# A change to a kernel

A Trainium2 kernel in Tile. Each change is traced through the code before it is run; then its result is given, and at the end why.

## The inputs

From the reference program:

~~~python
D_MODEL = 1024
BATCH = 1
SEQ = 512
DEPTH = 2
GRID_W = 64
CTX_LEN = 256
N_MIXERS = 2
N_FNET_LAYERS = (DEPTH + 1) // 2
N_RWKV_LAYERS = DEPTH // 2
N_VRES_LAYERS = N_RWKV_LAYERS - 1
FNET_GROUPS = 4
FNET_GROUP_DIM = D_MODEL // FNET_GROUPS
HEAD_SIZE = 64
N_HEADS = D_MODEL // HEAD_SIZE
D_DECAY_LORA = 64
D_AAA_LORA = 64
D_MV_LORA = 32
D_GATE_LORA = 128
N_DIRS = 2
N_EXPERTS = 16
D_EXPERT = 1024
CAPACITY_FACTOR = 2
NORM_EPS = 1e-6
LNX_EPS = 64e-5
CHUNK = 128
D_MIX = D_MODEL
GMLP_HEADS = 4
GMLP_HEAD_DIM = 64
GMLP_W = GMLP_HEADS * GMLP_HEAD_DIM
SSD_HEADS = 6
SSD_HEAD_DIM = 64
SSD_W = SSD_HEADS * SSD_HEAD_DIM
SSD_GROUPS = 2
SSD_STATE = 64
SSD_CONV = 4
SSD_XBC = SSD_W + 2 * SSD_GROUPS * SSD_STATE
MLA_HEADS = 6
MLA_NOPE = 64
MLA_ROPE = 32
MLA_V = 64
MLA_W = MLA_HEADS * MLA_V
MLA_Q_RANK = 384
MLA_KV_RANK = 256
ROPE_BASE = 10000.0
D_FF = 4 * D_MODEL
EPS = 1e-6
IN_WIDTHS = (2 * GMLP_W, SSD_W, SSD_XBC, SSD_HEADS, MLA_Q_RANK, MLA_KV_RANK, MLA_ROPE)
def setup_inputs(seed=0):
    out = dict(first_inputs(seed))
    for name, value in second_inputs(seed + 1).items():
        if name != "x":
            out[name + "_2"] = value
    return out
def setup_inputs(seed=0):
    import zlib
    import numpy as np
    out = dict(_drawn_inputs(seed))
    spreads = {}
    factors = {'ada_b': 3.055,
     'fnet_bo': 8.0,
     'rw_w1': 3.51,
     'rw_w2': 3.481,
     'rw_lnx_b': 8.0,
     'gmlp_v_norm_g_2': 8.0,
     'gmlp_b_s_2': 8.0,
     'ssd_conv_b_2': 2.832,
     'ssd_norm_g_2': 4.084,
     'mla_q_norm_g_2': 8.0,
     'mla_kv_norm_g_2': 8.0,
     'final_norm_g_2': 2.816}
    for name, (base, spread) in spreads.items():
        noise = np.random.default_rng([zlib.crc32(name.encode()), seed]).standard_normal(out[name].shape)
        drawn = base * np.exp(spread * noise) if base else spread * noise
        out[name] = __import__('jax').numpy.asarray(drawn.astype(out[name].dtype))
    for name, factor in factors.items():
        out[name] = (out[name] * factor).astype(out[name].dtype)
    return out
~~~

## The kernel

This version passes the check below. Parts that the changes do not touch are left out, as marked.

~~~python
import math
from contextlib import ExitStack, contextmanager
import numpy as np
import concourse.bass as bass
import concourse.tile as tile
from concourse import mybir
from concourse._compat import with_exitstack
F32 = mybir.dt.float32
F32R = mybir.dt.float32r
AF = mybir.ActivationFunctionType
ALU = mybir.AluOpType
AX = mybir.AxisListType
P = 128
D = 1024
# ... lines 15 to 28 stand in the diff
    return np.cos(ang) * scale, sin_sign * np.sin(ang) * scale
# ... lines 30 to 39 stand in the diff
    iotac = np.broadcast_to((np.arange(64)[None, :] - 32 * ((np.arange(4) // 2) % 2)[:, None]).reshape(1, 256), (P, 256))
    cx = (p % 64)[:, None]
    cc = (p % 32)[:, None]
    le = (p[:, None] <= p[None, :]).astype(np.float64)
    mbs = (le - 1.0) * 1e30
    out["k_misc"] = np.concatenate([ident, iota64, iotac, cx, cc, le, mbs, mbs.T], axis=1).astype(np.float32)
    t = np.arange(64)
    st = p[:, None] % 64
    masks = [st < t, st <= t, st >= t, st > t]
    reset = np.broadcast_to((np.arange(768) % 64 != 0)[None], (P, 768))
    blk = (p[:, None] // 64 == p[None] // 64)
    heads = (p[:, None] // 64 == np.arange(64)[None])
    out["k_rw"] = np.concatenate([reset] + masks + [blk, heads], axis=1).astype(np.float32)
    half = 16
    inv_freq = np.power(np.float32(10000.0), -np.arange(half, dtype=np.float32) / np.float32(half)).astype(np.float32)
    ang = (np.arange(T, dtype=np.float32)[None, :] * inv_freq[:, None]).astype(np.float32)
    c, s = np.cos(ang), np.sin(ang)
    out["k_rope"] = np.concatenate([np.tile(np.concatenate([c, c]), (4, 1)), np.tile(np.concatenate([-s, s]), (4, 1))], axis=1)
# ... lines 58 to 63 stand in the diff
    def __init__(self, ctx, tc, I):
        self.ctx, self.tc, self.nc, self.I = ctx, tc, tc.nc, I
        self.cp = ctx.enter_context(tc.tile_pool(name="cp", bufs=1))
        self.n = 0
        self.dq = 0
    def nm(self, s):
        self.n += 1
        return f"{s}_{self.n}"
    @contextmanager
    def slab(self, n, kb=2, wr=WR, ws=WS):
        with self.tc.tile_pool(name=self.nm("wp"), bufs=1) as wp, self.tc.tile_pool(name=self.nm("sl"), bufs=n) as sl, \
                self.tc.tile_pool(name=self.nm("ps"), bufs=8, space=bass.MemoryType.PSUM) as ps:
            self.wp, self.sl, self.NU, self.ps, self.wr, self.ws = wp, sl, n, ps, wr, ws
            yield
    def small(self, shape):
        return self.sl.tile(list(shape), F32, name=self.nm("s"), tag="s", bufs=12)
    def u(self, shape=(P, T), dt=F32, name="u"):
        return self.sl.tile(list(shape), dt, name=self.nm(name), tag="u", bufs=self.NU)
    def ur(self, shape=(P, T)):
        return self.u(shape, F32R, "r")
    def bank(self, tag="ps", bufs=8):
        return self.ps.tile([P, 512], F32, name=self.nm("b" + tag), tag=tag, bufs=bufs)
    def wraw(self, ap, k, n):
        t = self.wp.tile([P, k, n], F32, name=self.nm("wr"), tag="wr", bufs=self.wr)
        self.nc.sync.dma_start(t, ap)
        return t
    def wpair(self, shape):
        return [self.wp.tile(shape, F32R, name=self.nm(tag), tag=tag, bufs=self.ws) for tag in ("wh", "wl")]
    def wsplit(self, raw, pool=False):
        nc = self.nc
        hi, lo = self.wpair(list(raw.shape))
        nc.scalar.activation(hi, raw, AF.Copy)
        (nc.gpsimd if pool else nc.vector).tensor_sub(lo, raw, hi.bitcast(F32))
        return hi, lo
    def split(self, hi, lo, src, scale=None):
        nc = self.nc
        if scale is None:
            nc.scalar.activation(hi, src, AF.Copy)
            nc.vector.tensor_sub(lo, src, hi.bitcast(F32))
        else:
            nc.scalar.activation(hi, src, AF.Copy, scale=scale)
            nc.vector.scalar_tensor_tensor(lo, src, scale, hi.bitcast(F32), op0=ALU.mult, op1=ALU.subtract)
    def dense(self, W, n0, n1, moves, evac, K=D):
        kk = K // P
        Wv = W.rearrange("(k p) n -> p k n", p=P)
        for c0 in range(n0, n1, 256):
            c1 = min(c0 + 256, n1)
            js = list(range(0, c1 - c0, P))
            qs = [[self.bank() for _ in moves] for _ in js]
            for k0 in range(0, kk, 4):
                k1 = min(k0 + 4, kk)
                hi, lo = self.wsplit(self.wraw(Wv[:, k0:k1, c0:c1], k1 - k0, c1 - c0))
                for jj, j0 in enumerate(js):
                    j1 = min(j0 + P, c1 - c0)
                    for i, (xs, t) in enumerate(moves):
                        self.mm3(qs[jj][i][:j1 - j0, :t], [(hi[:, k - k0, j0:j1], lo[:, k - k0, j0:j1], xs[k][0], xs[k][1]) for k in range(k0, k1)],
                                 start=k0 == 0, stop=k1 == kk)
            for jj, j0 in enumerate(js):
                m = min(P, c1 - c0 - j0)
                for i, (xs, t) in enumerate(moves):
                    evac(i, (c0 + j0 - n0) // P, qs[jj][i][:m, :t], m)
    def mm3(self, q, parts, start=True, stop=True):
        nc = self.nc
        n = len(parts)
        for k, (wh, wl, xh, xl) in enumerate(parts):
            nc.tensor.matmul(q, wh, xh, start=start and k == 0, stop=False)
            nc.tensor.matmul(q, wh, xl, start=False, stop=False)
            nc.tensor.matmul(q, wl, xh, start=False, stop=stop and k == n - 1)
    def setup(self):
        nc, I, cp = self.nc, self.I, self.cp
        m = cp.tile([P, 450 + 3 * P], F32, name="misc")
# ... lines 135 to 138 left out
        self.ones = cp.tile([P, P], F32, name="ones")
        nc.vector.memset(self.ones, 1.0)
        self.router = []
        for i in range(2):
            r = cp.tile([P, KD, 16], F32, name=f"router{i}")
            nc.sync.dma_start(r, I["moe_router"][i].rearrange("(k p) e -> p k e", p=P))
            self.router.append(r)
        self.sel = cp.tile([16, 2, P], F32, name="sel")
        nc.sync.dma_start(self.sel, I["k_sel"].rearrange("e (j p) -> e j p", p=P))
        self.eps = cp.tile([P, 1], F32, name="eps")
        nc.vector.memset(self.eps, 1e-6)
        self.eps12 = cp.tile([P, 1], F32, name="eps12")
        nc.vector.memset(self.eps12, 1e-12)
        groups = [
            [("c", 8), ("c_ctx", 8), ("norm_g", 32), ("fnet_bo", 8), ("final_g", 8)],
            [("ada_b", 96), ("norm_mix_g_2", 16), ("norm_mlp_g_2", 16)],
            [("final_norm_g_2", 8), ("ssd_norm_g_2", 6), ("gmlp_v_norm_g_2", 4), ("mla_q_norm_g_2", 6),
             ("mla_kv_norm_g_2", 4), ("ssd_conv_w_2", 40), ("ssd_conv_b_2", 10)],
            [("rw_mix", 48), ("rw_w0", 16), ("rw_a0", 16), ("rw_kk", 8), ("rw_ka", 8), ("rw_rk", 8), ("rw_lnx_w", 8), ("rw_lnx_b", 8)],
        ]
        self.V = {}
        for gi, g in enumerate(groups):
            g = [e for e in g if e[0] in I]
            rows = sum(r for _, r in g)
            raw = self.u([P, P])
            o = 0
            for name, r in g:
                a = I[name]
                fl = a if len(a.shape) == 1 else a.rearrange({2: "a b -> (a b)", 3: "a b c -> (a b c)"}[len(a.shape)])
                nc.sync.dma_start(raw[o:o + r], fl.rearrange("(r p) -> r p", p=P))
                o += r
            q = self.bank()
            nc.tensor.transpose(q[:, :rows], raw[:rows], self.ident[:rows, :rows])
            col = cp.tile([P, rows], F32, name=f"vcol{gi}")
            nc.vector.tensor_copy(col, q[:, :rows])
            o = 0
            for name, r in g:
                self.V[name] = col[:, o:o + r]
                o += r
    def transpose_in(self, src, t, dst):
        nc = self.nc
        for a in range(t // P):
            for b in range(2):
                r = self.u()
                nc.sync.dma_start(r, src[a * P:(a + 1) * P, b * 512:(b + 1) * 512])
                q = self.bank()
                for k in range(4):
                    nc.tensor.transpose(q[:, k * P:(k + 1) * P], r[:, k * P:(k + 1) * P], self.ident)
                nc.scalar.activation(dst[:, 4 * b:4 * b + 4, a * P:(a + 1) * P], q.rearrange("p (k t) -> p k t", k=4), AF.Copy)
    def ada_prep(self):
        nc = self.nc
        cc = self.cp.tile([P, KD, 4], F32R, name="c4")
        s = self.u([P, KD, 2])
        nc.scalar.activation(s[:, :, 0], self.V["c"], AF.Silu)
        nc.scalar.activation(s[:, :, 1], self.V["c_ctx"], AF.Silu)
# ... lines 194 to 196 left out
        self.ada = [[None] * 6 for _ in range(2)]
    def ada_cols(self, layer, js):
        nc = self.nc
        Wv = self.I["ada_w"][layer].rearrange("(k p) n -> p k n", p=P)
        for j in js:
            row = [self.u([4, 512]) for _ in range(2)]
            for h in range(2):
                q = self.bank()
                for kp in range(4):
                    c0 = j * D + h * 512
                    hi, lo = self.wsplit(self.wraw(Wv[:, 2 * kp:2 * kp + 2, c0:c0 + 512], 2, 512))
                    for k2 in range(2):
                        k = 2 * kp + k2
                        nc.tensor.matmul(q[:4], self.c4[:, k], hi[:, k2], start=k == 0, stop=False)
                        nc.tensor.matmul(q[:4], self.c4[:, k], lo[:, k2], start=False, stop=k == KD - 1)
                nc.scalar.activation(row[h], q[:4], AF.Copy)
            q = self.bank()
            for k in range(KD):
                nc.tensor.transpose(q[:, 4 * k:4 * k + 4], row[k // 4][:, k % 4 * P:(k % 4 + 1) * P], self.ident[:4, :4])
            a4 = self.u([P, KD, 4])
            nc.vector.tensor_copy(a4, q[:, :32].rearrange("p (k c) -> p k c", c=4))
            r = self.cp.tile([P, KD, 2], F32, name=self.nm("ada"))
            nc.vector.tensor_add(r, a4[:, :, 0:2], a4[:, :, 2:4])
            b = self.V["ada_b"][:, layer * 48 + j * 8:layer * 48 + j * 8 + 8]
            nc.vector.tensor_add(r, r, b[:, :, None].to_broadcast([P, KD, 2]))
            self.ada[layer][j] = r
    def mod_vec(self, layer, which, s):
        nc = self.nc
        sc = self.ada[layer][3 * which + 1][:, :, s]
        sh = self.ada[layer][3 * which][:, :, s]
        g = self.V["norm_g"][:, (layer * 2 + which) * 8:(layer * 2 + which) * 8 + 8]
        A = self.cp.tile([P, KD], F32, name=self.nm("modA"))
        nc.vector.tensor_scalar_add(A, sc, 1.0)
        nc.vector.tensor_mul(A, A, g)
        B = self.cp.tile([P, KD], F32, name=self.nm("modB"))
        nc.vector.tensor_copy(B, sh)
        return A, B
    def rs(self, q, dim, t=T):
        nc = self.nc
        r = self.u()[:, :t]
        nc.scalar.activation(r, q, AF.Ln, bias=self.eps, scale=1.0 / dim)
        nc.scalar.activation(r, r, AF.Exp, scale=-0.5)
        return r
    def rsqrt(self, x, pool):
        nc = self.nc
        I32 = mybir.dt.int32
        y, w = [pool.tile(list(x.shape), F32, name=self.nm("nr"), tag="nr", bufs=4) for _ in range(2)]
        nc.vector.tensor_scalar(y.bitcast(I32), x.bitcast(I32), 1, None, op0=ALU.logical_shift_right)
        nc.vector.tensor_scalar(y.bitcast(I32), y.bitcast(I32), -1, 0x5F3759DF, op0=ALU.mult, op1=ALU.add)
        for i in range(4):
            nc.vector.tensor_mul(w, y, y)
            nc.vector.tensor_mul(w, w, x)
            nc.vector.tensor_scalar(w, w, -0.5, 1.5, op0=ALU.mult, op1=ALU.add)
            nc.vector.tensor_mul(x if i == 3 else y, y, w)
    def rstd(self, x, t):
        nc = self.nc
        q = self.bank()
        for k in range(KD):
            s = self.u()
            nc.scalar.activation(s[:, :t], x[:, k], AF.Square)
            nc.tensor.matmul(q[:, :t], self.ones, s[:, :t], start=k == 0, stop=k == KD - 1)
        return self.rs(q[:, :t], D, t)
    def modulate(self, x, t, A, B):
        nc = self.nc
        r = self.rstd(x, t)
        for k in range(KD):
            h = self.u()[:, :t]
            nc.vector.tensor_mul(h, x[:, k], r)
            nc.scalar.activation(h, h, AF.Identity, bias=B[:, k:k + 1], scale=A[:, k:k + 1])
# ... lines 266 to 319 stand in the diff
        cap = 2 * t // 16
        A, B = self.mod_vec(layer, 1, s)
        R = self.router[layer]
        hx = [[[self.ur() for _ in range(2)] for _ in range(nt)] for _ in range(2)]
        ql = self.bank()
        qt = None
        for k, h in self.modulate(x, t, A, B):
            nc.tensor.matmul(ql[:16, :t], R[:, k], h, start=k == 0, stop=k == KD - 1)
            if k % 4 == 0:
                qt = [self.bank() for _ in range(nt)]
            for a in range(nt):
                nc.tensor.transpose(qt[a][:, k % 4 * P:(k % 4 + 1) * P], h[:, a * P:(a + 1) * P], self.ident)
            if k % 4 == 3:
                for a in range(nt):
                    self.split(hx[0][a][k // 4], hx[1][a][k // 4], qt[a])
        lT = self.u([16, T])[:, :t]
        nc.scalar.activation(lT, ql[:16, :t], AF.Copy)
        lg = self.bank()
        for a in range(nt):
            nc.tensor.transpose(lg[:, 16 * a:16 * a + 16], lT[:, a * P:(a + 1) * P], self.ident[:16, :16])
        lv = lg[:, :16 * nt].rearrange("p (a e) -> p a e", e=16)
        st = self.small([P, 2, nt])
        mx, sm = st[:, 0], st[:, 1]
        nc.vector.tensor_reduce(mx, lv, axis=AX.X, op=ALU.max)
        aff = self.small([P, nt, 16])
        nc.vector.tensor_sub(aff, lv, mx[:, :, None].to_broadcast([P, nt, 16]))
        nc.scalar.activation(aff, aff, AF.Exp)
        nc.vector.tensor_reduce(sm, aff, axis=AX.X, op=ALU.add)
        nc.vector.reciprocal(sm, sm)
        nc.vector.tensor_mul(aff, aff, sm[:, :, None].to_broadcast([P, nt, 16]))
        q = self.bank()
        for a in range(nt):
# ... lines 352 to 354 left out
        for r in range(cap // 8):
            m8 = self.small([16, 8])
            nc.vector.max(m8, cur)
            nxt = self.u([16, T])[:, :t]
            nc.vector.match_replace(nxt, m8, cur, -1.0)
            cur = nxt
        mask = self.u([16, T])[:, :t]
        nc.vector.tensor_scalar(mask, cur, 0.0, None, op0=ALU.is_lt)
        slot, one = self.u([16, t]), self.u([16, t])
        nc.gpsimd.memset(one, 1.0)
        nc.vector.tensor_tensor_scan(slot, one, mask, 0.0, op0=ALU.mult, op1=ALU.add)
        nc.vector.tensor_mul(slot, slot, mask)
        nc.vector.tensor_scalar_add(slot, slot, -1.0)
        q = self.bank()
        for a in range(nt):
            nc.tensor.transpose(q[:, 16 * a:16 * a + 16], slot[:, a * P:(a + 1) * P], self.ident[:16, :16])
# ... lines 371 to 381 stand in the diff
        wg, wu, wd = I["moe_wg"][layer], I["moe_wu"][layer], I["moe_wd"][layer]
        M = P if two else 64
        XS, GT, YX, YC, HT = {}, {}, {}, {}, {}
        self.nsplit = 0
        def onehot(g):
            out = []
            for src, io in ((X, self.iota64[:, None, :].to_broadcast([P, 4, 64])),) + \
                    (((C, self.iotac.rearrange("p (e c) -> p e c", e=4)),) if two else ()):
                o = []
                sv = src["slotT"][:, :, 4 * g:4 * g + 4]
                for a in range(0, src["nt"], 2):
                    tl = self.ur([P, 2, 4, 64])
                    for i in range(2):
                        nc.vector.tensor_tensor(tl[:, i], sv[:, a + i, :, None].to_broadcast([P, 4, 64]), io, op=ALU.is_equal)
                        o.append(tl[:, i])
                out.append(o)
# ... lines 398 to 400 left out
        def gather(g, k, oh):
            q = self.bank()
            ks = slice(k % 4 * P, (k % 4 + 1) * P)
            for src, ohm, off in zip((X, C), oh, (0, 256)):
                m = 2 * src["nt"]
                i = 0
                for a in range(src["nt"]):
                    for hl in range(2):
                        nc.tensor.matmul(q[:, off:off + 256], src["hx"][hl][a][k // 4][:, ks], ohm[a].rearrange("p e c -> p (e c)"),
                                         start=i == 0, stop=i == m - 1, skip_group_check=True)
                        i += 1
            qx = q[:, :256].rearrange("p (e c) -> p e c", e=4)
            if not two:
                sh = self.ur([P, 4, 2, 64])
                self.split(sh[:, :, 0], sh[:, :, 1], qx)
                XS[g, k] = sh
                return
            sh, sl = self.pair([P, 4, M])
            qc = q[:, 256:].rearrange("p (e c) -> p e c", e=4)
            for par in range(2):
                for qq, o0 in ((qx, 64 * par), (qc, 64 - 64 * par)):
                    self.split(sh[:, par::2, o0:o0 + 64], sl[:, par::2, o0:o0 + 64], qq[:, par::2])
            XS[g, k] = (sh, sl)
        def gates(g, oh):
            q = self.bank()
            for el in range(4):
                e = 4 * g + el
                for src, ohm, r0 in zip((X, C), oh, (xcol(e), 64 - xcol(e))):
                    for a in range(src["nt"]):
                        nc.tensor.matmul(q[r0:r0 + 64, el:el + 1], ohm[a][:, el].bitcast(F32), src["aff"][:, a, e:e + 1],
                                         start=a == 0, stop=a == src["nt"] - 1, skip_group_check=True)
            gt = self.small([P, 4])
# ... lines 433 to 437 left out
        def work(n):
            for _ in range(min(n, len(jobs))):
                jobs.pop(0)()
        def proj(W, e, hs, ls, after=None):
            qs = [self.bank() for _ in range(2)]
            Wv = W[e].rearrange("(k p) n -> p k n", p=P)
            for k in range(KD):
                raw = self.wraw(Wv[:, k:k + 1], 1, D)
                self.nsplit += 1
                wh, wl = self.wsplit(raw, pool=self.nsplit % self.PSPLIT == 0)
                ops = [(a, wh) for a in hs(k)] + [(a, wl) for a in ls(k)]
                for i, (a, w) in enumerate(ops):
                    for h in range(2):
                        nc.tensor.matmul(qs[h][:a.shape[1]], a, w[:, 0, h * 512:(h + 1) * 512], start=k == 0 and i == 0,
                                         stop=k == KD - 1 and i == len(ops) - 1, skip_group_check=True)
                if after is not None:
                    after(k)
                work(self.JOBS)
            return qs
        def fold(q, r0=0):
            s = self.u()
            o = 64 - r0
            nc.scalar.activation(s[r0:r0 + 64], q[o:o + 64], AF.Copy)
            nc.vector.tensor_add(s[r0:r0 + 64], s[r0:r0 + 64], q[r0:r0 + 64])
            return s
        def ops_of(tl, el):
            if two:
                return [tl[0][:, el], tl[1][:, el]], [tl[0][:, el]]
            return [tl[:, el].rearrange("p a c -> p (a c)")], [tl[:, el, 0]]
        def gate(e):
            g, el = divmod(e, 4)
            qg = proj(wg, e, lambda k: ops_of(XS[g, k], el)[0], lambda k: ops_of(XS[g, k], el)[1])
            hid = [self.u() if two else fold(q) for q in qg]
# ... lines 471 to 473 left out
        def up(e, hid):
# ... lines 475 to 482 left out
            for h in range(2):
                nc.vector.tensor_mul(hid[h][:M], hid[h][:M], qu[h][:M] if two else fold(qu[h])[:M])
            def turn(h):
# ... lines 486 to 489 left out
                if two:
                    HT[e].append(self.pair([P, 4, M]))
# ... lines 492 to 515 left out
        def scatter(src, s, Y, e0, cvec):
# ... lines 517 to 524 left out
            def one(k):
                yh, yl = Y[k // 4]
                ks = slice(k % 4 * P, (k % 4 + 1) * P)
# ... lines 528 to 532 left out
        def add(e):
# ... lines 534 to 551 left out
    def rwkv_project(self, x, c, sc):
        nc, I, V = self.nc, self.I, self.V
# ... lines 554 to 557 left out
        for s, (src, t, o) in enumerate(((c, TC, 0), (x, T, TC))):
            A, B = self.mod_vec(1, 0, 1 - s)
# ... lines 560 to 591 left out
                nc.vector.scalar_tensor_tensor(m, xx[k][:, o:], V["rw_mix"][:, 8 * j + k:8 * j + k + 1], hs[k][:, o:], op0=ALU.mult, op1=ALU.add)
# ... lines 593 to 598 left out
        only = ((TC, T),)
        def lora1(X, raw, parts, func):
            hi, lo = self.wsplit(raw)
            out = u3(F32R), u3(F32R)
            for (o, t), (xs, _) in zip(parts, moves(X, parts)):
                q = self.bank()
                self.mm3(q[:, :t], [(hi[:, k], lo[:, k], xs[k][0], xs[k][1]) for k in range(KD)])
                src = q[:, :t]
                if func is not None:
                    f = self.u([P, T])[:, :t]
                    nc.scalar.activation(f, q[:, :t], func)
                    src = f
                self.split(out[0][:, o:o + t], out[1][:, o:o + t], src)
            return out
        def lora2(W, hid, base, dst):
            raw = self.wraw(W.rearrange("d j n -> (d j) n")[:, None, :], 1, D)
            hi, lo = self.wsplit(raw)
# ... lines 616 to 624 left out
        def stage1(W):
            raw = self.wp.tile([P, KD, P], F32, name=self.nm("wr"), tag="wr", bufs=self.wr)
# ... lines 627 to 632 left out
                nc.vector.scalar_tensor_tensor(m, xx[k][:, o:], V["rw_mix"][:, 8 * j + k:8 * j + k + 1], hs[k][:, o:], op0=ALU.mult, op1=ALU.add)
# ... lines 634 to 643 left out
        def evk(i, n, q, rows):
# ... lines 645 to 648 left out
            if i == 1:
                nc.sync.dma_start(sc["k"][n], kt[n])
                kkv = V["rw_kk"][:, n:n + 1]
                sq, kk = u3(), u3()
# ... lines 653 to 674 left out
        raw = self.wraw(I["rw_g1"][0].rearrange("(k p) n -> p k n", p=P), KD, P)
        hid = lora1(X, raw, only, AF.Sigmoid)
        self.dense(I["rw_g2"][0], 0, D, [([(hid[0][:, TC:], hid[1][:, TC:])], T)], ev("g"), K=P)
    def rwkv_scan(self, sc):
        nc, tc, V, I = self.nc, self.tc, self.V, self.I
# ... lines 680 to 684 left out
        with ExitStack() as es:
            rp = es.enter_context(tc.tile_pool(name="rk", bufs=1))
            self.ps = es.enter_context(tc.tile_pool(name="rkps", bufs=1, space=bass.MemoryType.PSUM))
            def tl(shape, tag, bufs, dt=F32):
# ... lines 689 to 697 left out
            M = rp.tile([112, 32, 32], F32, name="lnM")
# ... lines 699 to 758 left out
            def early(p, rT):
# ... lines 760 to 765 left out
                ks = tl([P, T], "t2", 4)
# ... lines 767 to 885 left out
            def chain(S, before):
# ... lines 887 to 898 left out
                def one(step):
                    cd = (step, 3 - step if step < 4 else 15 - step)
                    qs = [self.bank("ch", CH) for _ in range(2)]
# ... lines 902 to 979 left out
            E = {0: early(0, project(0))}
# ... lines 981 to 990 left out
    def rwkv_out(self, x, sc):
        nc = self.nc
        g1 = self.ada[1][2][:, :, 0]
        H = []
# ... lines 995 to 1013 left out
    def prep2(self):
        nc, I, cp = self.nc, self.I, self.cp
        def bc(name, n, ap):
            tl = cp.tile([P, n], F32, name=name)
# ... lines 1018 to 1030 left out
    def layer2(self, l, x):
        nc, I = self.nc, self.I
        V = self.V
        Win = I["w_in_2"][l]
        mix = [None] * 8
        H = self.xsplit(x, V["norm_mix_g_2"][:, 8 * l:8 * l + 8])
# ... lines 1037 to 1039 left out
        raw = self.wp.tile([P, KD, 70], F32, name=self.nm("wr"), tag="wr", bufs=self.wr)
        for d0, d1, s0 in ((0, 32, 2182), (32, 48, 2198), (48, 64, 2182), (64, 70, 1536)):
            nc.sync.dma_start(raw[:, :, d0:d1], Wv[:, :, s0:s0 + d1 - d0])
        hi, lo = self.wsplit(raw)
# ... lines 1044 to 1061 left out
        H = self.xsplit(x, gm)
# ... lines 1063 to 1065 left out
        for part in range(4):
            F = []
# ... lines 1068 to 1079 left out
    def xsplit(self, x, g):
        H = []
# ... lines 1082 to 1085 left out
    def mla(self, l, mv, r, Win, krope, cosT, sinT, mix):
        nc, I, V = self.nc, self.I, self.V
        out = {}
        for name, n0, nt in (("q", 1542, 3), ("kv", 1926, 2)):
# ... lines 1090 to 1092 left out
            def ev(i, n, q, rows, nt=nt, C=C, qq=qq, g=g):
                c = self.u()
                nc.vector.tensor_mul(c, q, r)
                sq = self.u()
# ... lines 1097 to 1113 left out
        for h in range(6):
            if h % 2 == 0:
                raw = self.wraw(Wq[:, :, 96 * h:96 * h + 192], 3, 192).rearrange("p k (h n) -> p k h n", h=2)
# ... lines 1117 to 1121 left out
            hi, lo = qh[:, :, h % 2], ql[:, :, h % 2]
            q = self.bank()
            self.mm3(q, [(hi[:, k], lo[:, k], Cq[k][0], Cq[k][1]) for k in range(3)])
            qT, qs = self.u(), self.u()
# ... lines 1126 to 1130 left out
            hi, lo = kh[:, :, hs], kl[:, :, hs]
# ... lines 1132 to 1169 left out
    def ssd(self, l, mv, r, Win, sm, mix):
        nc, I, V = self.nc, self.I, self.V
        cp = self.cp
# ... lines 1173 to 1193 left out
        def sm46(name):
            return cp.tile([P, 4, 6], F32, name=name, tag=name, bufs=1)
# ... lines 1196 to 1201 left out
        nc.scalar.activation(e, e, AF.Exp, scale=-1.0)
# ... lines 1203 to 1234 left out
        for g in range(2):
            q = self.bank()
            gr = slice(64 * g, 64 * g + 64)
            for c in range(4):
                cs = slice(c * P, (c + 1) * P)
# ... lines 1240 to 1260 left out
        for i in range(3):
            qy = self.bank()
            for hh in range(2):
# ... lines 1264 to 1266 left out
                o = slice(64 * hh, 64 * hh + 64)
# ... lines 1268 to 1274 left out
                for c in range(4):
                    cs = slice(c * P, (c + 1) * P)
                    nc.vector.scalar_tensor_tensor(w[:, cs], q[:, cs], acol[:, c, h:h + 1], self.mbs, op0=ALU.subtract, op1=ALU.add)
                nc.scalar.activation(w, w, AF.Exp)
                for c in range(4):
                    cs = slice(c * P, (c + 1) * P)
                    nc.vector.scalar_tensor_tensor(w[:, cs], w[:, cs], dt[:, c, h:h + 1], cbt[g][:, cs], op0=ALU.mult, op1=ALU.mult)
                for c in range(4):
                    cs = slice(c * P, (c + 1) * P)
                    nc.tensor.matmul(qy[o, cs], xt[c][:, 64 * h:64 * h + 64], w[:, cs], start=True, stop=c == 0, skip_group_check=True)
                    if c:
                        nc.tensor.matmul(qy[o, cs], hp[c - 1][gr, h % 3], cs_[gr, cs], start=False, stop=True, skip_group_check=True)
            y = self.u()
            nc.vector.scalar_tensor_tensor(y, xb[i], self.dsk[:, l, i:i + 1], qy, op0=ALU.mult, op1=ALU.add)
            nc.vector.tensor_mul(y, y, zs[i])
            s = self.u()
            nc.scalar.activation(s, y, AF.Square)
            yt.append(y)
# ... lines 1293 to 1299 left out
        gn = V["ssd_norm_g_2"][:, 3 * l:3 * l + 3]
        rr = [self.rs(q0, 192), self.rs(q1, 192)]
        for i, a, b, g in ((0, 0, 128, 0), (1, 0, 64, 0), (1, 64, 128, 1), (2, 0, 128, 1)):
            nc.vector.scalar_tensor_tensor(yt[i][a:b], yt[i][a:b], gn[a:b, i:i + 1], rr[g][a:b], op0=ALU.mult, op1=ALU.mult)
        for i in range(3):
            mix[2 + i] = self.pair()
            self.split(mix[2 + i][0], mix[2 + i][1], yt[i])
    def gmlp(self, l, mv, r, Win, mix):
        nc, I, V = self.nc, self.I, self.V
        uv = []
        def ev(i, n, q, rows):
            uv.append(self.u())
            nc.vector.tensor_mul(uv[n], q, r)
            nc.scalar.activation(uv[n], uv[n], AF.Gelu_apprx_tanh)
        self.dense(Win, 0, 512, mv, ev)
# ... lines 1315 to 1326 left out
        sq = []
        for i in range(2):
            sq.append(self.u())
            nc.scalar.activation(sq[i], uv[2 + i], AF.Square)
        rv = self.rs(self.colsum(sq), 256)
        gv = V["gmlp_v_norm_g_2"][:, 2 * l:2 * l + 2]
        for i in range(2):
            nc.vector.scalar_tensor_tensor(uv[2 + i], uv[2 + i], gv[:, i:i + 1], rv, op0=ALU.mult, op1=ALU.mult)
        vt = []
        for c in range(4):
            q = self.bank()
            for i in range(2):
                nc.tensor.transpose(q[:, i * P:(i + 1) * P], uv[2 + i][:, c * P:(c + 1) * P], self.ident)
            vt.append(self.u([P, 2, P]))
            nc.scalar.activation(vt[c], q[:, :256].rearrange("p (i d) -> p i d", i=2), AF.Copy)
        for i in range(2):
            q = self.bank()
            for hh in range(2):
                for c in range(4):
                    nc.tensor.matmul(q[64 * hh:64 * hh + 64, c * P:(c + 1) * P], vt[c][:, i, 64 * hh:64 * hh + 64], wst[:, 2 * i + hh],
                                     start=True, stop=True, skip_group_check=True)
# ... lines 1348 to 1350 left out
            nc.vector.tensor_mul(m2, m2, uv[i])
            mix[i] = self.pair()
            self.split(mix[i][0], mix[i][1], m2)
    def norm_inplace(self, x, g):
        r = self.rstd(x, T)
        for k in range(KD):
            self.nc.vector.scalar_tensor_tensor(x[:, k], x[:, k], g[:, k:k + 1], r, op0=ALU.mult, op1=ALU.mult)
    def store_out(self, x, t, dst):
        nc = self.nc
        for a in range(t // P):
            for b in range(2):
                o = self.u()
                q = self.bank()
                for k in range(4):
                    nc.tensor.transpose(q[:, k * P:(k + 1) * P], x[:, 4 * b + k, a * P:(a + 1) * P], self.ident)
                nc.scalar.activation(o, q, AF.Copy)
                nc.sync.dma_start(dst[a * P:(a + 1) * P, b * 512:(b + 1) * 512], o)
@with_exitstack
def tile_model(ctx, tc, I, out):
    K = _K(ctx, tc, I)
    dp = ctx.enter_context(tc.tile_pool(name="dr", bufs=1, space=bass.MemoryType.DRAM))
    sc = K.rwkv_scratch(dp)
    flat = "p k t -> p (k t)"
    with tc.tile_pool(name="xc", bufs=1) as xp:
        xT = xp.tile([P, KD, T], F32, name="xT")
        cT = xp.tile([P, KD, TC], F32, name="cT")
# ... lines 1377 to 1391 stand in the diff
            K.rwkv_project(xT, cT, sc)
    K.rwkv_scan(sc)
    with tc.tile_pool(name="xc2", bufs=1) as xp, K.slab(58, wr=5):
        xT = xp.tile([P, KD, T], F32, name="xT")
        nc.sync.dma_start(xT.rearrange(flat), sc["x"])
        K.rwkv_out(xT, sc)
        K.moe(1, [(xT, T)])
        K.norm_inplace(xT, K.V["final_g"])
        K.layer2(0, xT)
# ... lines 1401 to 1407 stand in the diff
        "mla_q_norm_g_2", "mla_w_qb_2", "mla_kv_norm_g_2", "mla_w_kvb_2", "w_out_2", "norm_mlp_g_2", "mlp_w1_2", "mlp_w2_2",
        "final_norm_g_2"]
_OUTS = [((1, 512, 1024), "float32")]
def kernel(**inputs):
    import numpy as _np
    import concourse.bacc as _bacc
    import concourse.tile as _tile
    from concourse import mybir as _mybir
# ... lines 1416 to 1422 stand in the diff
    (shape, dtype), = _OUTS
    out = nc.dram_tensor("out_0_dram", shape, _mybir.dt.from_np(_np.dtype(dtype)), kind="ExternalOutput").ap()
    with _tile.TileContext(nc, schedule_with_timeline_sim=True) as tc:
        tile_model(tc, args, out)
    r = _run(nc, [arrays], core_ids=[0])
    return r.results[0]["out_0_dram"]
~~~

## The check

Each version is built for the chip and then run in the instruction-level simulator with its race detector on. The run must end, and the outputs must be finite and agree with the reference within bounds. A version can fail by a data race, a semaphore race, a deadlock, NaN or inf, wrong values, a read of memory that it has not written, or a refusal by the build. The simulator fills memory that was never written with NaN and refuses most reads of bytes that still belong to an earlier tile. Tile gives a tile its slot at its first write; tiles of one tag take their slots in the order in which the code first writes them, while other ready work may be reordered; a deadlock over slots is found when the kernel is built.

## Change 1, to the kernel above

~~~diff
--- before.py
+++ after.py
@@ -15,14 +15,6 @@
 KD = 8
 T = 512
 TC = 256
-def _hilo(a):
-    a = np.asarray(a, np.float64)
-    u = a.astype(np.float32).view(np.uint32)
-    hi = ((u + np.uint32(0x7FF) + ((u >> np.uint32(12)) & np.uint32(1))) & np.uint32(0xFFFFF000)).view(np.float32)
-    lo = (a - hi.astype(np.float64)).astype(np.float32)
-    ul = lo.view(np.uint32)
-    lo = ((ul + np.uint32(0x7FF) + ((ul >> np.uint32(12)) & np.uint32(1))) & np.uint32(0xFFFFF000)).view(np.float32)
-    return np.stack([hi, lo])
 def _dft(n, scale, sin_sign=1.0):
     i = np.arange(n, dtype=np.float64)
     ang = 2.0 * np.pi * (np.outer(i, i) % n) / n
@@ -30,10 +22,16 @@
 def _shape_constants():
     out = {}
     c, s = _dft(256, 1.0 / 16.0)
-    out["k_cs"] = _hilo(np.concatenate([c, s], axis=1).reshape(2, P, 512))
+    even = np.arange(256) % 2 == 0
+    k = np.concatenate([c[:, :P], s[:, :P]], axis=1).astype(np.float64)
+    k[:, 0] = even / 16.0
+    k[:, P] = (1 - even) / 16.0
+    out["k_cs"] = k.reshape(2, P, 256)
     for n in (T, TC):
-        c, s = _dft(n, 1.0 / math.sqrt(n), -1.0)
-        out[f"k_t{n}"] = _hilo(np.stack([c, s]).reshape(2, n // P, P, n))
+        c, s = _dft(n, 1.0 / 16.0, -1.0)
+        c[0] = (np.arange(n) % 2 == 0) / 16.0
+        out[f"k_t{n}"] = np.stack([c[:n // 2], s[:n // 2]]).reshape(2, n // 256, P, n)
+    out["k_odd"] = (np.arange(T) % 2 / 16.0)[None]
     p = np.arange(P)
     ident = np.eye(P)
     iota64 = np.broadcast_to(np.arange(64)[None], (P, 64))
@@ -58,6 +56,15 @@
     e = np.arange(16)[:, None]
     out["k_sel"] = np.concatenate([p[None] // 64 - e, np.array([1, 3, 0, 2])[p[None] // 32] - e], axis=1).astype(np.float32)
     return {k: np.ascontiguousarray(v, dtype=np.float32) for k, v in out.items()}
+def _layouts(a):
+    out = {}
+    for name, t in (("x", T), ("ctx", TC)):
+        out[name + "_rev"] = a[name][0][[t // 2] + list(range(t - 1, t // 2, -1))]
+    rows = []
+    for g in range(0, D, 256):
+        rows += list(range(g, g + P + 1)) + list(range(g + 255, g + P, -1))
+    out["fnet_wo_rows"] = a["fnet_wo"][0][rows]
+    return {k: np.ascontiguousarray(v) for k, v in out.items()}
 class _K:
     WR, WS = 7, 4
     PSPLIT, JOBS = 3, 1
@@ -266,54 +273,130 @@
             yield k, h
     def pair(self, shape=(P, T)):
         return self.ur(shape), self.ur(shape)
-    def fnet(self, s, x, t):
-        nc, tc, I = self.nc, self.tc, self.I
-        nt = t // P
-        cs = [[self.ur() for _ in range(2)] for _ in range(2)]
-        for h in range(2):
-            for k in range(2):
-                nc.gpsimd.dma_start(cs[h][k], I["k_cs"][h, k])
-        w = 512 // t
-        tb = [[[None] * nt for _ in range(2)] for _ in range(2)]
-        for h in range(2):
+    def fold(self, src, rev, t):
+        nc = self.nc
+        nh = t // 256
+        ss = self.small([P, 2 * nh])
+        raw = []
+        for a in range(nh):
+            raw.append([])
+            for i, s in enumerate((src, rev)):
+                raw[a].append([self.u() for _ in range(2)])
+                for h in range(2):
+                    nc.sync.dma_start(raw[a][i][h], s[a * P:(a + 1) * P, h * 512:h * 512 + 512])
+        part = self.small([P, 2 * nh, 2])
+        for a in range(nh):
+            for i in range(2):
+                for h in range(2):
+                    sq = self.u()
+                    nc.scalar.activation(sq, raw[a][i][h], AF.Square, accum_out=part[:, 2 * a + i, h:h + 1])
+        nc.vector.tensor_add(ss, part[:, :, 0], part[:, :, 1])
+        nc.vector.tensor_scalar(ss, ss, 1.0 / D, 1e-6, op0=ALU.mult, op1=ALU.add)
+        self.rsqrt(ss, self.sl)
+        out = []
+        for a in range(nh):
+            out.append([])
+            for h in range(2):
+                p, m = raw[a][0][h], raw[a][1][h]
+                nc.scalar.activation(m, m, AF.Copy, scale=ss[:, 2 * a + 1:2 * a + 2])
+                d = self.u()
+                r = ss[:, 2 * a:2 * a + 1]
+                nc.vector.scalar_tensor_tensor(d, p, r, m, op0=ALU.mult, op1=ALU.subtract)
+                nc.vector.scalar_tensor_tensor(p, p, r, m, op0=ALU.mult, op1=ALU.add)
+                pr = []
+                for v in (p, d):
+                    pr.append(self.pair())
+                    self.split(*pr[-1], v)
+                out[a].append(pr)
+        return out
+    def table(self, ap, shape):
+        t = self.u(shape)
+        self.nc.sync.dma_start(t, ap)
+        pr = self.pair(shape)
+        self.split(*pr, t)
+        return pr
+    def tables(self, t):
+        return [[self.table(self.I[f"k_t{t}"][v, a], [P, t]) for v in range(2)] for a in range(t // 256)]
+    def dft_tokens(self, E, t, tb, odd):
+        nc = self.nc
+        nh = t // 256
+        out = []
+        for k in range(KD):
+            h, ks = k // 4, slice(k % 4 * P, k % 4 * P + P)
+            out.append([])
             for v in range(2):
-                for a in range(0, nt, w):
-                    tl = self.ur([P, w, t])
-                    nc.gpsimd.dma_start(tl, I[f"k_t{t}"][h, v, a:a + w].rearrange("k p n -> p k n"))
-                    for i in range(w):
-                        tb[h][v][a + i] = tl[:, i]
+                q = self.bank()
+                if v == 0:
+                    for hl in range(2):
+                        nc.tensor.matmul(q[:, :t], E[0][h][1][hl][0:1, ks], odd[:, :t], start=hl == 0, stop=False)
+                self.mm3(q[:, :t], [(E[a][h][v][0][:, ks], E[a][h][v][1][:, ks], *tb[a][v]) for a in range(nh)], start=v == 1)
+                o = self.u()[:, :t]
+                nc.scalar.activation(o, q[:, :t], AF.Copy)
+                out[k].append(o)
+        return out
+    def dft_features(self, s, G, t, cs):
+        nc = self.nc
         A, B = self.mod_vec(0, 0, s)
-        H = []
-        for k, h in self.modulate(x, t, A, B):
-            H.append(self.pair([P, t]))
-            self.split(H[k][0], H[k][1], h)
+        Bs = self.cp.tile([P, KD], F32, name=self.nm("modBs"))
+        nc.vector.tensor_scalar_mul(Bs, B, math.sqrt(t))
+        nc.vector.tensor_scalar_mul(A, A, 16.0 / math.sqrt(t))
         F = []
         for g in range(4):
-            uv = []
-            for a in range(nt):
-                q = self.bank()
-                ts = slice(a * P, (a + 1) * P)
-                self.mm3(q, [(H[2 * g + k][0][:, ts], H[2 * g + k][1][:, ts], cs[0][k], cs[1][k]) for k in range(2)])
-                uv.append(self.pair())
-                self.split(uv[a][0], uv[a][1], q)
-            for j in range(2):
-                q = self.bank()
-                parts = []
-                for a in range(nt):
-                    for v in range(2):
-                        o = v * 256 + j * P
-                        parts.append((uv[a][0][:, o:o + P], uv[a][1][:, o:o + P], tb[0][v][a], tb[1][v][a]))
-                self.mm3(q[:, :t], parts)
+            H = []
+            for k in (2 * g, 2 * g + 1):
+                ak = A[:, k:k + 1]
+                g0 = self.small([P, 1])
+                nc.vector.scalar_tensor_tensor(g0, G[k][0][:, 0:1], ak, Bs[:, k:k + 1], op0=ALU.mult, op1=ALU.add)
+                H.append([])
+                for v in range(2):
+                    hi, lo = self.pair([P, t])
+                    self.split(hi, lo, G[k][v], ak)
+                    if v == 0:
+                        nc.vector.tensor_copy(hi[:, 0:1], g0)
+                        nc.vector.tensor_sub(lo[:, 0:1], g0, hi[:, 0:1].bitcast(F32))
+                    H[-1].append((hi, lo))
+            qs = [self.bank()[:, :t] for _ in range(2)]
+            for v in range(2):
+                self.mm3(qs[v], [(cs[0][:, k, v * P:v * P + P], cs[1][:, k, v * P:v * P + P], *H[k][v]) for k in range(2)])
+            for i, (k, hl) in enumerate(((0, 0), (0, 1), (1, 0), (1, 1))):
+                nc.tensor.matmul(qs[1][0:1], cs[0][:, k, P:P + 1], H[k][0][hl], start=i == 0, stop=i == 3, skip_group_check=True)
+            e, d = self.u()[:, :t], self.u()[:, :t]
+            nc.scalar.activation(e, qs[0], AF.Copy)
+            nc.vector.tensor_sub(d, e, qs[1])
+            nc.vector.tensor_add(e, e, qs[1])
+            for f in (e, d):
                 F.append(self.pair([P, t]))
-                self.split(F[-1][0], F[-1][1], q[:, :t])
-        g1 = self.ada[0][2][:, :, s]
-        gb = self.cp.tile([P, KD], F32, name=self.nm("gb"))
-        nc.vector.tensor_mul(gb, g1, self.V["fnet_bo"])
+                self.split(*F[-1], f)
+        return F
+    def fnet_out(self, streams, F):
+        nc = self.nc
+        g1 = [self.ada[0][2][:, :, s] for s in range(2)]
+        gb = [self.cp.tile([P, KD], F32, name=self.nm("gb")) for _ in range(2)]
+        for s in range(2):
+            nc.vector.tensor_mul(gb[s], g1[s], self.V["fnet_bo"])
         def evac(i, n, q, rows):
+            x, t = streams[i]
             y = self.u()[:, :t]
-            nc.scalar.activation(y, q, AF.Identity, bias=gb[:, n:n + 1], scale=g1[:, n:n + 1])
+            nc.scalar.activation(y, q, AF.Identity, bias=gb[i][:, n:n + 1], scale=g1[i][:, n:n + 1])
             nc.vector.tensor_add(x[:, n], x[:, n], y)
-        self.dense(I["fnet_wo"][0], 0, D, [(F, t)], evac)
+        self.dense(self.I["fnet_wo_rows"], 0, D, [(F[s], streams[s][1]) for s in range(2)], evac)
+    def fnet(self, streams):
+        I = self.I
+        src = [(I["x"][0], I["x_rev"]), (I["ctx"][0], I["ctx_rev"])]
+        tb = self.tables(T)
+        odd = self.table(I["k_odd"], [1, T])[0]
+        E = self.fold(*src[0], T)
+        G = [self.dft_tokens(E, T, tb, odd)]
+        self.ada_cols(0, [1, 0])
+        tb = self.tables(TC)
+        E = self.fold(*src[1], TC)
+        G.append(self.dft_tokens(E, TC, tb, odd))
+        cs = self.table(I["k_cs"].rearrange("k p n -> p k n"), [P, 2, 256])
+        for s, (x, t) in enumerate(streams):
+            self.transpose_in(src[s][0], t, x)
+        F = [self.dft_features(s, G[s], t, cs) for s, (x, t) in enumerate(streams)]
+        self.ada_cols(0, [2])
+        self.fnet_out(streams, F)
     def route(self, layer, s, x, t):
         nc, I = self.nc, self.I
         nt = t // P
@@ -371,11 +454,13 @@
         slotT = self.small([P, nt, 16])
         nc.vector.tensor_copy(slotT, q[:, :16 * nt].rearrange("p (a e) -> p a e", e=16))
         return dict(hx=hx, aff=aff, slot=slot, slotT=slotT, t=t, nt=nt, x=x)
-    def moe(self, layer, streams):
+    def moe(self, layer, streams, between=None):
         nc, tc, I = self.nc, self.tc, self.I
         two = len(streams) == 2
         sel = self.sel
         st = [self.route(layer, s, x, t) for s, (x, t) in enumerate(streams)]
+        if between is not None:
+            between()
         X = st[0]
         C = st[1] if two else None
         g2 = [self.ada[layer][5][:, :, s] for s in range(2)]
@@ -1377,15 +1462,10 @@
         with K.slab(55):
             K.setup()
             K.prep2()
-            K.transpose_in(I["x"][0], T, xT)
-            K.transpose_in(I["ctx"][0], TC, cT)
             K.ada_prep()
-            K.ada_cols(0, [1, 0, 2])
-            K.fnet(0, xT, T)
-            K.fnet(1, cT, TC)
+            K.fnet([(xT, T), (cT, TC)])
             K.ada_cols(0, [4, 3, 5])
-            K.ada_cols(1, [1, 0, 2, 4, 3, 5])
-            K.moe(0, [(xT, T), (cT, TC)])
+            K.moe(0, [(xT, T), (cT, TC)], lambda: K.ada_cols(1, [1, 0, 2, 4, 3, 5]))
         with K.slab(36, 3):
             nc = tc.nc
             nc.sync.dma_start(sc["x"], xT.rearrange(flat))
@@ -1401,7 +1481,7 @@
         K.layer2(1, xT)
         K.norm_inplace(xT, K.V["final_norm_g_2"])
         K.store_out(xT, T, out[0])
-_INS = ["x", "c", "ctx", "c_ctx", "ada_w", "ada_b", "norm_g", "fnet_wo", "fnet_bo", "rw_mix", "rw_wr", "rw_wk", "rw_wv", "rw_wo",
+_INS = ["x", "c", "ctx", "c_ctx", "ada_w", "ada_b", "norm_g", "fnet_bo", "rw_mix", "rw_wr", "rw_wk", "rw_wv", "rw_wo",
         "rw_w0", "rw_w1", "rw_w2", "rw_a0", "rw_a1", "rw_a2", "rw_g1", "rw_g2", "rw_kk", "rw_ka", "rw_rk", "rw_lnx_w", "rw_lnx_b",
         "moe_router", "moe_wg", "moe_wu", "moe_wd", "final_g", "norm_mix_g_2", "w_in_2", "gmlp_v_norm_g_2", "gmlp_w_s_2",
         "gmlp_b_s_2", "ssd_conv_w_2", "ssd_conv_b_2", "ssd_dt_bias_2", "ssd_a_log_2", "ssd_d_2", "ssd_norm_g_2",
@@ -1416,7 +1496,7 @@
     from concourse.bass_utils import run_bass_kernel_spmd as _run
     nc = _bacc.Bacc("TRN2", target_bir_lowering=False, num_devices=1)
     arrays, args = {}, {}
-    for name, a in [(n, inputs[n]) for n in _INS] + list(_shape_constants().items()):
+    for name, a in [(n, inputs[n]) for n in _INS] + list(_shape_constants().items()) + list(_layouts(inputs).items()):
         a = _np.ascontiguousarray(a)
         arrays[f"in_{name}_dram"] = a
         args[name] = nc.dram_tensor(f"in_{name}_dram", a.shape, _mybir.dt.from_np(a.dtype), kind="ExternalInput").ap()
~~~

### Trace

1. The diff, hunk by hunk.
- `_hilo` is removed; `k_cs` becomes [2,128,256], `k_t{n}` becomes [2,n/256,128,n], `k_odd` [1,512] is new.
- `_layouts` adds `x_rev`, `ctx_rev`, `fnet_wo_rows`.
- `fnet` is replaced by `fold`, `table(s)`, `dft_tokens`, `dft_features`, `fnet_out` and a new `fnet`: tag "u" (55 slots), "s" (12), "nr" (4), "ps" (8 banks).
- `moe` gains `between`, which runs `ada_cols(1, ...)` after routing.
- `tile_model` drops its `transpose_in` and `ada_cols` calls into `fnet` and `moe`; `_INS` drops `fnet_wo`, and `_layouts` arrays become inputs.

2. Is the name `fold` doubled? The `fold(q, r0=0)` in `moe` is a local function, the new one a method. No clash. `I["fnet_wo"]` is used only in the removed lines of the printed code; `_layouts(inputs)` reads it on the host.

3. Token fold. `x_rev` row 0 is token t/2, row j is token t-j, 256 rows for T. With N = x·rstd, `p` row j = N[j]+N[t-j], row 0 = N0+N[t/2]; `d` is the difference. The cosine row 0 needs N0+(-1)^n N[t/2]: `c[0]` = even/16 takes `p` row 0 at even n, and `odd` takes `E[0][h][1]` row 0, which is `d`, at odd n. The sine row 0 is zero. 1/16 is exact, so `odd` as hi alone suffices. The K=1 matmul with `start=hl == 0` writes 128 partitions by t columns, and `mm3(..., start=v == 1)` adds on for v=0 and starts afresh for v=1. Correct.

4. Scale. Tables carry 1/16, and `A` times `16.0 / math.sqrt(t)` gives 1/√t. The shift B is constant over tokens, so it contributes B·√t at frequency 0 of the cosine part only: `Bs`, patched into column 0 through `g0`. `A` and `B` are fresh `cp` tiles from `ada_cols(0, [1, 0])`, issued before `dft_features`.

5. Feature stage. With Gs = -sin sums, output m is Cc·Gc + Ss·Gs, and output 256-m is Cc·Gc - Ss·Gs: `e` and `d`. For row 0, `qs[0]` holds the even-feature sum of Gc and `qs[1][0:1]` is overwritten with the odd-feature sum, giving e = output 0 and d = output 128. Row j of `d` is output 256-j, and `rows` = g..g+128, then g+255 down to g+129, agrees. Does the second `start=True` in `qs[1]` spoil the first group? The Trainium skill, page "PSUM — Partial Sum Buffer", states that such a matmul clears bits, not data, over the bank's written quadrant; the first group is complete, and partitions 1 to 127 keep their values. Matmuls complete in program order on that engine. The arithmetic holds.

6. Operands. `tensor_sub(d, e, qs[1])` has one PSUM input. `rsqrt(ss, self.sl)` works on [128,4] fp32 and writes `ss` on its last trip. The new matmul `qs[1][0:1]` has a float32r stationary of one column; the Trainium skill does not say whether float32r matmuls permit so narrow an output, so a refusal stays possible but cannot be shown.

7. Slots of tag "u", first stream, at peak. `tables(T)`: 4 pairs = 8, the staging tile freed after each split. `odd`: hi lives until the end of the second `dft_tokens`; lo is released after its write. `fold`: 8 raw tiles, one `sq` at a time, then 16 E tiles; each (a,h) trip frees two raw. `dft_tokens` adds 16 `o` tiles: 8+1+16+16 = 41 of 55. E and `tb` then free, leaving G[0] 16 + odd 1.

8. Second stream. `ada_cols` adds 3 short-lived tiles. `tables(TC)` 4, E 8, G[1] 16: 17+28 = 45. A [128,256] tile still takes a whole slot. After it: G 32, `cs` pair 2 = 34. `transpose_in` takes one transient slot at a time.

9. `dft_features`, s=0. Per group: 8 H tiles, with the 4 G tiles freed as each split ends; then `e`, `d`, then 4 F tiles.
- g=0 starts at 34. After H: 34+8-4 = 38, briefly 39; `e` is written while H is live (39), `d` waits on the end of `qs[1]`, H frees, F adds 4, e and d free: 34.
- Each group nets zero: g=3 ends with F[0] 16, G[1] 16, `cs` 2 = 34.
- s=1 repeats and ends at F 32. `fnet_out` adds `y` tiles. No peak nears 55.
Banks: `dense` takes 2×2 = 4 per column block, `dft_features` 2, within 8.

10. `transpose_in` now follows the token stage. `xT` and `cT` are first read in `evac` of `fnet_out`, after it. `ada[0][2]` is set by `self.ada_cols(0, [2])` one line before `fnet_out`. Both are written before use.

11. `between` runs with the routing results live: `hx` is 2×4×2 = 16 for X and 8 for C, plus two `slot` tiles, 26. `ada_cols` needs 3 slots, one bank at a time, and the "wr"/"wh"/"wl" tags as before. `moe(0)` reads only `ada[0]`; `ada[1]` is first read in `rwkv_project`, later. Tag "s": `ss`, `part`, `g0` die early; routing keeps `aff` and `slotT`, four tiles.

12. Space. The pool `sl` gains tag "nr": 4 small slots of 16 bytes per partition plus padding, and only where `rsqrt` is called on it. `cp` gains two `modBs` tiles. The "u" slot stays 2 KiB: `[P, 2, 256]` fp32 is 2048 bytes. The base total depends on lines left out, so it cannot be formed; the growth is small.

13. `accum_out=part[:, 2 * a + i, h:h + 1]`: for T, indices 0..3 by 0..1 fill all 8 elements of [128,4,2]; for TC, 0..1 by 0..1. Each is written once before `tensor_add(ss, part[:, :, 0], part[:, :, 1])`. `odd[:, :t]` reads partition 0 only, which `split` wrote. The rewrites of `hi[:, 0:1]` and `lo[:, 0:1]` follow the split and precede the matmuls under tile dependencies. The removed gpsimd DMAs take no explicit waits with them.

14. Weighing. The mathematics, indices, slot counts and write-before-read checks close. What remains possible is a build refusal of the one-column float32r matmul or of the K=1 matmul, neither shown by a printed line. The riskiest access is the overwrite of `qs[1][0:1]`, closed by `start=i == 0` coming after the finished `mm3` group. The forecast is a pass.

Verdict before the run: it passes the check (chance of passing: 62 in 100).

### Result

The version passed the check.

## Why change 1 passed

A near version was refused by the build:

~~~text
ValueError: only gpsimd can initiate dmas that cast (dtypes that differ, or float32r to float32r), but attempted to cast in_=AP(tensor=DRamTensorHandle(name='in_k_t512_dram', shape=VecI64([2, 2, 2, 128, 512]), dtype=dt.float32r, base_partition=0, manual_sbuf_range=None, manual_base_name=None, donated_from=None), offset=0, ap=[[512, 128], [1, 512]], const_val=None, runtime_checks=(), dep_tracking_offset=None) to out=AP(tensor=Tile(name='r_53_266', shape=VecI64([128, 512]), dtype=dt.float32r, base_partition=0, manual_sbuf_range=None, manual_base_name=None, donated_from=None), offset=0, ap=[[512, 128], [1, 512]], const_val=None, runtime_checks=(), dep_tracking_offset=None)
[cut]
~~~

From that version to this one (the hunks that bear on the fault; 3 others are left out):

~~~diff
--- before.py
+++ after.py
@@ -32,12 +24,12 @@
     c, s = _dft(256, 1.0 / 16.0)
     even = np.arange(256) % 2 == 0
-    k = np.concatenate([c[:, :P], s[:, :P]], axis=1)
+    k = np.concatenate([c[:, :P], s[:, :P]], axis=1).astype(np.float64)
     k[:, 0] = even / 16.0
     k[:, P] = (1 - even) / 16.0
-    out["k_cs"] = _hilo(k.reshape(2, P, 256))
+    out["k_cs"] = k.reshape(2, P, 256)
     for n in (T, TC):
         c, s = _dft(n, 1.0 / 16.0, -1.0)
         c[0] = (np.arange(n) % 2 == 0) / 16.0
-        out[f"k_t{n}"] = _hilo(np.stack([c[:n // 2], s[:n // 2]]).reshape(2, n // 256, P, n))
+        out[f"k_t{n}"] = np.stack([c[:n // 2], s[:n // 2]]).reshape(2, n // 256, P, n)
     out["k_odd"] = (np.arange(T) % 2 / 16.0)[None]
     p = np.arange(P)
@@ -319,12 +311,14 @@
         return out
     def table(self, ap, shape):
-        t = self.ur(shape)
-        self.nc.sync.dma_start(t, ap.bitcast(F32R))
-        return t
-    def dft_tokens(self, E, t):
-        nc, I = self.nc, self.I
+        t = self.u(shape)
+        self.nc.sync.dma_start(t, ap)
+        pr = self.pair(shape)
+        self.split(*pr, t)
+        return pr
+    def tables(self, t):
+        return [[self.table(self.I[f"k_t{t}"][v, a], [P, t]) for v in range(2)] for a in range(t // 256)]
+    def dft_tokens(self, E, t, tb, odd):
+        nc = self.nc
         nh = t // 256
-        tb = [[[self.table(I[f"k_t{t}"][hl, v, a], [P, t]) for hl in range(2)] for v in range(2)] for a in range(nh)]
-        odd = self.table(I["k_odd"][:, :t], [1, t])
         out = []
         for k in range(KD):
~~~

The weakest place was the load of the DFT tables, which the matmuls need as float32r pairs. The Trainium skill, page "DMA: Bandwidth & Descriptors", states that only GpSimd may issue a casting DMA, and that a float32r destination always counts as a cast because a float32r source is read as float32. The message gives the same rule: "dtypes that differ, or float32r to float32r".

The near version had `t = self.ur(shape)` followed by `self.nc.sync.dma_start(t, ap.bitcast(F32R))`. The bitcast made both dtypes equal, yet the transfer still counted as a cast on the sync queue. The message names it: source `in_k_t512_dram`, whose shape [2, 2, 2, 128, 512] shows the leading hi/lo axis of `_hilo`, and destination `r_53_266`, a [128, 512] tile carrying the "r" name of `ur`.

This version loads with `t = self.u(shape)` and `self.nc.sync.dma_start(t, ap)`, float32 on both sides. `self.split(*pr, t)` then writes the float32r pair on ScalarE and VectorE, so no DMA has a float32r destination in `table`. The host therefore supplies plain float32 tables without the hi/lo axis. The original kernel also loaded into `ur` tiles, and was protected by issuing those loads with `nc.gpsimd.dma_start`. A run on a chip: not run.

The trace in hindsight. The forecast was right. Steps 3 to 5 and 7 to 9 carried it, but no step tested the DMA in `table`; step 13 dismissed the removed gpsimd loads without noting that they cast.

Step 1, "drops its `transpose_in` and `ada_cols` calls": `K.ada_cols(0, [4, 3, 5])` stays in `tile_model`. Step 4, "fresh `cp` tiles from `ada_cols(0, [1, 0])`": `mod_vec` makes `A` and `B`; `ada_cols` supplies its inputs.

Step 11's "reads only `ada[0]`" and step 12's space total rested on left-out lines. The pass settles the space, the one-column float32r matmul and the K=1 matmul for the build and simulator, not for the chip.

To carry over. When a change moves a load from the GpSimd queue to the sync queue, check the destination tile's dtype: a float32r destination is a cast even with a bitcast source. Such data either stays on GpSimd or lands as float32 and is converted by a compute engine.
